# A change to a kernel

A Trainium2 kernel in raw Bass. Each change is traced through the code before it is run; then its result is given, and at the end why.

## The inputs

From the reference program:

~~~python
D_MODEL = 1024
BATCH = 1
SEQ = 256
DEPTH = 2
HEAD_DIM = 64
Q_BLOCK = 128
ROPE_THETA = 10000.0
NORM_EPS = 1e-6
A_HEADS = 8
A_KV_HEADS = 2
IDX_HEADS = 4
IDX_DIM = 64
DSA_TOPK = 256
B_HEADS = 8
B_KV_HEADS = 2
SWA_WINDOW = 128
C_HEADS = 8
C_KV_HEADS = 2
CMP_STRIDE = 16
CMP_LEN = 2 * CMP_STRIDE
CMP_HIDDEN = 128
SLC_BLOCK = 64
SLC_TOPN = 16
NSA_WINDOW = 512
D_HEADS = 8
Q_LORA = 256
KV_LORA = 128
NOPE_DIM = 64
ROPE_DIM = 32
V_DIM = 64
N_EVEN = (DEPTH + 1) // 2
N_ODD = DEPTH // 2
AB_SPLITS = (A_HEADS * HEAD_DIM, A_KV_HEADS * HEAD_DIM, A_KV_HEADS * HEAD_DIM, IDX_HEADS * IDX_DIM, IDX_DIM, IDX_HEADS, A_HEADS * HEAD_DIM, B_HEADS * HEAD_DIM, B_KV_HEADS * HEAD_DIM, B_KV_HEADS * HEAD_DIM, B_HEADS * HEAD_DIM)
AB_COLS = sum(AB_SPLITS)
AB_WIDTH = (A_HEADS + B_HEADS) * HEAD_DIM
CD_SPLITS = (C_HEADS * HEAD_DIM,) + (C_KV_HEADS * HEAD_DIM,) * 6 + (C_HEADS * 3, C_HEADS * HEAD_DIM, Q_LORA, KV_LORA, ROPE_DIM, D_HEADS * V_DIM)
DEPTH_2 = 1
N_MOD = 6
def setup_inputs(seed=0):
    out = dict(first_inputs(seed))
    for name, value in second_inputs(seed + 1).items():
        if name != "x":
            out[name + "_2"] = value
    return out
def setup_inputs(seed=0):
    import zlib
    import numpy as np
    out = dict(_drawn_inputs(seed))
    spreads = {}
    factors = {'a_qk_norm': 8.0,
     'a_kidx_norm': 3.982,
     'b_qk_norm': 8.0,
     'b_sinks': 64.0,
     'cd_norm': 4.69,
     'c_q_norm': 8.0,
     'c_k_norm': 8.0,
     'c_cmp_pe': 4.367,
     'd_q_lat_norm': 8.0,
     'd_kv_lat_norm': 7.853,
     'd_nope_norm': 8.0,
     'd_rope_norm': 8.0,
     'norm1_g_2': 40.739,
     'lambda_q1_2': 8.0,
     'lambda_k1_2': 8.0,
     'lambda_q2_2': 3.318,
     'lambda_k2_2': 8.0,
     'subln_g_2': 200.0,
     'pool_scale_2': 4.389,
     'norm2_g_2': 24.718,
     'b_router_group_2': 44.443,
     'b_router_expert_2': 48.363,
     'final_g_2': 25.505}
    for name, (base, spread) in spreads.items():
        noise = np.random.default_rng([zlib.crc32(name.encode()), seed]).standard_normal(out[name].shape)
        drawn = base * np.exp(spread * noise) if base else spread * noise
        out[name] = jnp.asarray(drawn.astype(out[name].dtype))
    for name, factor in factors.items():
        out[name] = (out[name] * factor).astype(out[name].dtype)
    return out
~~~

## The kernel

This version passes the check below. Parts that the changes do not touch are left out, as marked.

~~~python
import math
from contextlib import ExitStack
import numpy as np
import concourse.bass as bass
from concourse import mybir
P = 128
D = 1024
SEQ = 256
NT = SEQ // P
KD = D // P
HD = 64
NEG = -1.0e30
# ... lines 13 to 16 left out
NE = 32
FC = 4
CAP = 32
QUADS = NE // 4
SLOTS = 6
SLOT = 4096
# ... lines 23 to 35 left out
def columns(order):
    at, out = 0, {}
    for name, _, n in order:
# ... lines 39 to 43 left out
CONST_SIZES = [("ident", P), ("before", P), ("iota", CAP), ("cos64", NT * 64), ("sin64", NT * 64), ("cos32", NT * 32),
# ... lines 45 to 64 left out
def build(nc, x, ab_w, ab_out_w, cd_w, cmp_w1, cmp_w2, uq_w, ukv_w, cd_out_w, ada_w, ada_b, in_w, pool_mt, pool_w,
# ... lines 66 to 69 left out
    with ctx:
# ... lines 71 to 73 left out
        stage_of, before_stage = {}, {}
        def stages(suffix, adds):
            at = 0
            for tag, n in adds:
                stage_of[tag + suffix], before_stage[tag + suffix] = "all" + suffix, at
# ... lines 79 to 81 left out
                         ("cdm", 4, 2, 2), ("e1x", 4, 2, 2), ("eq", 4, 2, 2), ("em", 4, 2, 2), ("mx", 4, 2, 2)]
        stages("_T", [s[0:2] for s in turned_stages])
        stages("_Ta", [(s[0], s[2]) for s in turned_stages])
        stages("_Tv", [(s[0], s[3]) for s in turned_stages])
# ... lines 86 to 91 stand in the diff
            name = stage_of.get(name, name)
            if name not in made:
                made[name] = ctx.enter_context(nc.semaphore("s_" + name))
            return made[name]
        ring = [sb(f"ring{i}", [P, SLOT]) for i in range(SLOTS)]
        X = sb("X", [P, NT, D])
        hT = sb("hT", [P, KD, SEQ])
        Y = sb("Y", [P, NT, AB_N])
        MOD = sb("MOD", [P, 6, D])
# ... lines 101 to 105 left out
        SMB = sb("SMB", [P, SM_N])
# ... lines 107 to 109 left out
        st = sb("st", [P, 64])
        st2 = sb("st2", [P, 64])
        rs = sb("rs", [P, 64])
# ... lines 113 to 128 left out
        WT = sb("WT", [P, NT, NE])
        banks = ctx.enter_context(nc.psum_tensor("banks", [P, 8, 512], F32))
        bank = [banks[:, i, :] for i in range(8)]
        MK = sb("MK", [P, NT, NE])
        PM = sb("PM", [P, NT, NE])
# ... lines 134 to 143 left out
        ident = const("ident")
        scrA = PB[:, :, :].rearrange("p a n -> p (a n)")
        scrB = PTB[:, :, :, :].rearrange("p a b n -> p (a b n)")
        mod_flat = MOD[:, :, :].rearrange("p a n -> p (a n)")
# ... lines 148 to 174 left out
        HID = qt_flat[0:64, 2304:2560]
        HG = qt_flat[:, 2560:2688]
        ones = qt_flat[:, 2688:2816]
        YE = qt_flat[:, 2816:3840]
# ... lines 179 to 184 stand in the diff
        def add_cols(tag, w, total, some=None, k=KD):
            for c in range(*(some or (0, -(-total // 512)))):
                n = min(512, total - 512 * c)
                chunks.append((f"{tag}{c}", [(0, k * n, k, rows(w, k)[:, :, 512 * c:512 * c + n])],
# ... lines 189 to 202 left out
        half, first = KD // 2 * AB_WIDTHS[0], rows(ab_w, KD)[:, :, 0:AB_WIDTHS[0]]
# ... lines 204 to 231 left out
        index = {c[0]: i for i, c in enumerate(chunks)}
# ... lines 233 to 236 left out
        for i, c in enumerate(chunks):
# ... lines 238 to 247 left out
        def eslot(j):
            return (E0 + j) % SLOTS
# ... lines 250 to 278 left out
        def last_quad(q):
            return isinstance(q, int) and q == QUADS - 1
# ... lines 281 to 325 left out
        def _(sp):
            def load_x(t):
                sp.dma_start(X[:, t, :], x[t * P:(t + 1) * P, :]).then_inc(sem(f"ld_x{t}"), 16)
# ... lines 329 to 331 left out
            off, n, k, src = first_rows
            sp.dma_start(ring[0][:, off:off + n].rearrange("p (k n) -> p k n", k=k), src).then_inc(sem("ld_first"), 16)
            for i, (name, parts, _) in enumerate(chunks):
# ... lines 335 to 341 left out
                for off, n, k, src in parts:
                    dst = ring[i % SLOTS][:, off:off + n].rearrange("p (k n) -> p k n", k=k)
                    sp.dma_start(dst, src).then_inc(sem(f"slot{i % SLOTS}"), 16)
# ... lines 345 to 356 left out
            def load_expert(j, e):
                k = KD if j % 3 < 2 else FC
                sp.dma_start(ring[eslot(j)][:, :].rearrange("p (k n) -> p k n", k=k), srcs[j % 3](e))\
                  .then_inc(sem(f"slot{eslot(j)}"), 16)
# ... lines 361 to 380 left out
            sp.dma_start(extra[:, :].unsqueeze(1), down2[:, 3:4, :]).then_inc(sem("ahead2"), 16)
# ... lines 382 to 389 left out
            sp.dma_start(SMB[:, KD:KD + D].unsqueeze(1), down2[:, 2:3, :]).then_inc(sem("ahead2"), 16)
# ... lines 391 to 402 left out
            sp.dma_start(X[:, :, :], down2[:, 0:2, :]).then_inc(sem("ahead2"), 16)
            def load_pairs(slot_free):
# ... lines 405 to 410 left out
                with sp.Fori(2, NE // 2 - 1) as i:
# ... lines 412 to 417 left out
                for j in (2, 3, 4, 5):
                    slot_free(j, NE - 4 + j // 3)
                    load_expert(j, NE - 2 + j // 3)
            def load_gathered(j, e, freed_by):
                sp.wait_ge(*upto("g_down" if j % 3 == 2 else "g_gu", freed_by + 1))
                if e % 4 == 2 and j % 3 == 0:
                    load_third_gate(e)
                else:
                    load_expert(j, e)
            def dense_free(j, e):
                if j % 3 < 2:
# ... lines 429 to 434 stand in the diff
                for j in range(3):
                    load_gathered(j, 4, 0)
                load_gathered(5, 3, 1)
                load_gathered(3, 5, 1)
# ... lines 439 to 441 left out
                for e in range(6, NE - 2):
                    for j in range(1 if e == 6 else 0, 3):
                        once_in_four = e % 2 == 0 and j == 0
                        load_gathered(3 * (e % 2) + j, e, e - 4 if once_in_four else e - 2)
                for e in (NE - 2, NE - 1):
                    for j in range(2):
                        load_gathered(3 * (e % 2) + j, e, e - 4 if e % 2 == 0 and j == 0 else e - 2)
# ... lines 449 to 464 stand in the diff
                 ("cdq0", 16, 8), ("kc", 32, 2), ("cdq1", 24, 8), ("dh0", 0, 24), ("dh1", 24, 24), ("e10", 0, 1), ("e11", 1, 1),
                 ("esub0", 0, 4), ("esub1", 4, 4), ("moe0", 0, 1), ("moe1", 1, 1),
                 ("fin0", 0, 1), ("fin1", 1, 1)]
        ROOT = {r[0]: i + 1 for i, r in enumerate(ROOTS)}
        @block.gpsimd
        def _(pool):
            pool.memset(mhalf[:, :], -0.5).then_inc(sem("half"), 1)
            pool.wait_ge(*upto("half", 1))
            for n, (name, a, k) in enumerate(ROOTS):
                r = N_CMP if name == "kc" else P
                pool.wait_ge(*upto("ms", n + 1))
                pool.tensor_tensor(rs[0:r, a:a + k], st2[0:r, a:a + k], mhalf[0:r, a:a + k], ALU.pow)\
                    .then_inc(sem("root"), 1)
                if name == "dh1":
                    for t in range(NT):
# ... lines 480 to 482 left out
                        pool.tensor_tensor(q3, q3, small("gain_dq").unsqueeze(1).to_broadcast([P, 8, 96]), ALU.mult)\
                            .then_inc(sem("l_gain"), 1)
                        pool.tensor_tensor(k3[:, :, 0:64], k3[:, :, 0:64],
                                           small("gain_dk").unsqueeze(1).to_broadcast([P, 8, 64]), ALU.mult)\
                            .then_inc(sem("l_gain"), 1)
        @block.scalar
        def _(act):
            def sumsq(src, dst, name, scratch):
                act.activation(scratch, src, ACT.Square, accum_out=dst).then_inc(sem(name), 1)
            def turned_last(t, half):
                act.wait_ge(*upto("mx_T", 2 * t + half + 1))
                act.activation(hT[:, 4 * half:4 * half + 4, t * P:(t + 1) * P],
                               bank[half][:, :].rearrange("p (k n) -> p k n", k=4), ACT.Copy)\
                   .then_inc(sem("mx_Tv" if half else "mx_Ta"), 1)
            def last_squares(t, c):
                n = 2 * t + c
                act.wait_ge(*upto("wout_x", 2 * c + t + 1))
                act.activation(part((1024, 1536, 2816, 3328)[n], 512)[:, 0, :], X[:, t, 512 * c:512 * c + 512], ACT.Square, scale=1.0 / 32,
                               accum_out=st[:, n:n + 1]).then_inc(sem("moe_ss"), 1)
            def turned_rows(tag, t, col=None):
                act.wait_ge(*upto(tag + "_T", 2 * t + 1))
                ts = slice(t * P, (t + 1) * P)
                if col is None:
                    act.activation(hT[:, 0:4, ts], bank[4 + 2 * t][:, :].rearrange("p (k n) -> p k n", k=4), ACT.Copy)\
# ... lines 507 to 509 left out
                for k in range(4):
                    ins = act.activation(hT[:, k, ts], bank[4 + 2 * t][:, k * P:(k + 1) * P], ACT.Copy,
                                         scale=SMB[:, a + k:a + k + 1])
                ins.then_inc(sem(tag + "_Ta"), 1)
            def evac_cols(tag, total, own=None):
                for c in range(-(-total // 512)):
                    n = min(512, total - 512 * c)
                    act.wait_ge(*upto(tag + "_mm", 2 * c + 1))
                    act.activation(Y[:, 0, 512 * c:512 * c + n], win_bank(c, 0)[:, 0:n], ACT.Copy)\
# ... lines 519 to 528 left out
            def exp_unit(u):
# ... lines 530 to 534 left out
                scale = 96 ** -0.5 if kind == "D" else 0.125
# ... lines 536 to 541 left out
            def evac_PT(u):
# ... lines 543 to 547 left out
                act.activation(PTB[:, u % 2, 0:nb, :], banks[:, b:b + nb, :], ACT.Copy).then_inc(sem("ptA"), 1)
# ... lines 549 to 567 left out
            act.wait_ge(*upto("root", ROOT["ab1"]))
# ... lines 569 to 578 left out
            def query_squares(c, t, squares):
                act.wait_ge(*upto("abin_mm", 2 * c + t + 1))
                act.activation(squares, bank[t][:, :], ACT.Square, scale=token_root(t)).then_inc(sem("ab_sq"), 1)
                take_ab(c, t)
            for t in range(NT):
                act.wait_ge(*upto("abin_mm", t + 1))
                act.activation(scrA[:, 512 + 64 * t:576 + 64 * t], bank[t][:, AB["ki"]:AB["ki"] + 64], ACT.Square,
                               scale=token_root(t), accum_out=st[:, 32 * t:32 * t + 1])
# ... lines 587 to 596 left out
            act.activation(QT[:, 10:12, :], bank[4][:, :], ACT.Copy).then_inc(sem("abi_Ta"), 1)
            act.wait_ge(*upto("abi_T", 2))
            act.activation(QT[:, 12, :], bank[5][:, 0:256], ACT.Copy).then_inc(sem("abi_Ta"), 1)
# ... lines 600 to 604 left out
            act.wait_ge(*upto("ms", ROOT["abk1"]))
# ... lines 606 to 608 left out
            act.activation(QT[:, 8:10, :], bank[4][:, :], ACT.Copy).then_inc(sem("abB_Ta"), 1)
            for i in range(2):
                act.wait_ge(*upto("abB_T", 2 + i))
                act.activation(QT[:, 4 + 2 * i:6 + 2 * i, :], bank[5 + i][:, :], ACT.Copy).then_inc(sem("abB_Ta"), 1)
# ... lines 613 to 615 left out
            def turned_queries():
                for i in range(2):
                    act.wait_ge(*upto("abA_T", 1 + i))
                    act.activation(QT[:, 2 * i:2 * i + 2, :], bank[4 + 2 * i][:, :], ACT.Copy).then_inc(sem("abA_Ta"), 1)
# ... lines 620 to 648 left out
            act.activation(tmp[:, 0:128], bank[5][:, 0:128], ACT.Copy).then_inc(sem("cmp_c"), 1)
# ... lines 650 to 660 left out
            for half in range(2):
                act.wait_ge(*upto("ukv_mm", half + 1))
                b3 = bank[2 + half][:, :].rearrange("p (h d) -> p h d", h=4)
                act.activation(Dk[:, 0, :].rearrange("p (h d) -> p h d", h=8)[:, 4 * half:4 * half + 4, 0:64],
                               b3[:, :, 0:64], ACT.Copy).then_inc(sem("d_a"), 1)
                act.activation(Dv[:, 0, 256 * half:256 * half + 256].rearrange("p (h d) -> p h d", h=4),
                               b3[:, :, 64:128], ACT.Copy).then_inc(sem("d_a"), 1)
# ... lines 668 to 670 left out
            act.activation(Dq[0][:, 0:512], bank[7][:, :], ACT.Copy).then_inc(sem("d_a"), 1)
            act.wait_ge(*upto("uq_mm", 2))
            for t in range(NT):
                act.activation(Dq[t][:, 512:768], bank[2][:, 256 * t:256 * t + 256], ACT.Copy).then_inc(sem("d_a"), 1)
# ... lines 675 to 686 left out
            act.activation(QT[:, 4:6, :], bank[4][:, :], ACT.Copy).then_inc(sem("cdc_Ta"), 1)
            act.wait_ge(*upto("cdc_T", 3))
            act.activation(QT[:, 2:4, :], bank[7][:, :], ACT.Copy).then_inc(sem("cdc_Ta"), 1)
# ... lines 690 to 699 left out
            def turned_compressed():
                for t in range(NT):
                    act.wait_ge(*upto("c_T", t + 1))
                    act.activation(scrB[:, P * t:P * t + P], bank[4 + t][:, 0:P], ACT.Copy).then_inc(sem("c_Ta"), 1)
# ... lines 704 to 727 left out
            for j in range(0, 4, 2):
                act.wait_ge(*upto("eq_T", j + 1))
                act.activation(QT[:, 2 * j:2 * j + 2, :], bank[4 + j % 4][:, :], ACT.Copy).then_inc(sem("eq_Ta"), 1)
# ... lines 731 to 756 left out
            act.wait_ge(*upto("g_x", 1))
            act.activation(XG[:, 0:4, :], bank[0][:, :].rearrange("p (k n) -> p k n", k=4), ACT.Copy)\
# ... lines 759 to 764 left out
            def silu_gates(e, first=False):
                for c in range(FC):
                    act.wait_ge(*upto("gu_mm", e * FC + (c + 1)))
                    if c == 0 and not first:
                        act.wait_ge(*upto("hid", e * FC))
                    act.activation(sig[:, c, :], bank[c][:, 0:SEQ], ACT.Silu).then_inc(sem("hid_e"), 1)
            def take_tokens(q, half):
                act.wait_ge(*upto("g_x", 2 * q + half + 1))
                act.wait_ge(*upto("g_gu", 4 * q))
                act.activation(XG[:, 4 * half:4 * half + 4, :],
                               bank[3 * half][:, :].rearrange("p (k n) -> p k n", k=4), ACT.Copy).then_inc(sem("g_xc"), 1)
# ... lines 776 to 780 left out
            def take_hidden(e):
                act.wait_ge(*upto("g_ht", e + 1))
                if e > 0:
                    act.wait_ge(*upto("g_down", e))
                act.activation(HG, hidden_psum(e // 4)[:, 0:128], ACT.Copy).then_inc(sem("g_hc"), 1)
            act.wait_ge(*upto("flag", 1))
            crowded = act.value_load(crowd[0:1, 0:1], min_val=0, max_val=1)
            with act.If(crowded == 0):
                for e in range(NE):
                    gathered_silu(e)
                    take_hidden(e)
                    if e % 4 == 3 and e // 4 + 1 < QUADS:
                        for half in range(2):
# ... lines 794 to 800 stand in the diff
                    silu_gates(e)
                for t in range(NT):
                    act.wait_ge(*upto("res", t + 1))
                    squares_of_x("fin", t)
        @block.vector
        def _(v):
            count = {}
            def go(ins, name):
                ins.then_inc(sem(name), 1)
                count[name] = count.get(name, 0) + 1
            def link(ins, name="dve"):
                go(ins, name)
                v.wait_ge(*upto(name, count[name]))
            roots = [0]
            def means(k, scale, rws=P, a=0, eps=EPS):
                go(v.tensor_scalar(st2[0:rws, a:a + k], st[0:rws, a:a + k], scale, eps, ALU.mult, ALU.add), "ms")
            def rooted():
                roots[0] += 1
                v.wait_ge(*upto("root", roots[0]))
            def root(k, scale, rws=P):
                means(k, scale, rws)
                rooted()
            def turned_rows(tag, t, col=None):
                v.wait_ge(*upto(tag + "_T", 2 * t + 2))
                dst = hT[:, 4:8, t * P:(t + 1) * P]
                src = bank[5 + 2 * t][:, :].rearrange("p (k n) -> p k n", k=4)
                if col is None:
                    go(v.tensor_copy(dst, src), tag + "_Tv")
                else:
                    a = SM[col][0]
                    go(v.tensor_tensor(dst, src, bc_dim(SMB[:, a + 4:a + 8], 4, P), ALU.mult), tag + "_Tv")
# ... lines 832 to 836 left out
            def scale_x(name, t, rows_=None):
# ... lines 838 to 840 left out
                if rows_ is None:
                    go(v.tensor_scalar(Y[:, t, 0:D], X[:, t, :], rs[:, t:t + 1], None, ALU.mult), name + "_xn")
                else:
                    go(v.scalar_tensor_tensor(out=Y[:, t, 0:D], in0=Y[:, t, 0:D], scalar=rs[:, t:t + 1],
                                              in1=MOD[:, rows_[1], :], op0=ALU.mult, op1=ALU.add), name + "_xn")
            def add_x(tag, j, gate=None, scale=None):
                product = part(0, 512)[:, 0, :] if tag == "wout" else tmp[:, :]
                c, t = j // 2, j % 2
                cols = slice(512 * c, 512 * c + 512)
                v.wait_ge(*upto(tag + "_mm", j + 1))
                src = bank[j % 4][:, :]
                if gate is not None:
                    link(v.tensor_tensor(product, src, MOD[:, gate, cols], ALU.mult))
                    src = product
                link(v.tensor_tensor(X[:, t, cols], X[:, t, cols], src, ALU.add), tag + "_x")
# ... lines 856 to 861 left out
            def add_and_norm(tag, name, turned, gate=None, rows_=None, col=None, beside=lambda n: None):
                scale = None if rows_ is None else rows_[0]
# ... lines 864 to 893 left out
            def max_unit(u):
# ... lines 895 to 898 left out
                scale = 96 ** -0.5 if kind == "D" else 0.125
# ... lines 900 to 971 left out
            def weigh(c, ks=range(KD)):
# ... lines 973 to 977 left out
                acc = ada_acc(c)
# ... lines 979 to 985 left out
            def ada(c):
                v.wait_ge(*upto("ada_s", c + 1))
                v.wait_ge(*upto("ld_b", 16 if c < 7 else 32 if c < 10 else 48))
                cols = mod_flat[:, 512 * c:512 * c + 512]
# ... lines 990 to 1004 left out
            def latent_norm(t):
# ... lines 1006 to 1010 left out
                v.wait_ge(*upto("dve", count["dve"]))
# ... lines 1012 to 1047 left out
            def rooted_heads(z, n, at, gains):
# ... lines 1049 to 1053 left out
                v.wait_ge(*upto("dve", count["dve"]))
# ... lines 1055 to 1091 left out
            def index_sum(t):
                K, wi, work = P * (t + 1), Y[:, t, AB["wi"]:AB["wi"] + 4], index_scores(t)
                v.wait_ge(*upto("idx_r", 2 * t + 2))
                for h in range(4):
                    src = index_relu(t, h % 2)[:, h // 2, :]
# ... lines 1097 to 1393 left out
            def place(t):
                v.wait_ge(*upto("place", t + 1))
                link(v.tensor_tensor(PM[:, t, :], PM[:, t, :], bank[2][:, NE * t:NE * t + NE], ALU.add))
                v.tensor_tensor(SEL[:, t, :].rearrange("p (s n) -> p s n", s=4),
                                const("iota").unsqueeze(1).to_broadcast([P, 4, CAP]),
                                PM[:, t, 0:4].unsqueeze(2).to_broadcast([P, 4, CAP]), ALU.is_equal).then_inc(sem("g_sel"), 1)
# ... lines 1400 to 1417 left out
            def add_experts(t):
                v.wait_ge(*upto("gated", 2 * t + 2))
                v.tensor_tensor(X[:, t, :], X[:, t, :], yacc[t], ALU.add).then_inc(sem("res"), 1)
            def dense_experts():
# ... lines 1422 to 1429 left out
                for b in range(4):
                    v.tensor_copy(X[:, b // 2, 512 * (b % 2):512 * (b % 2) + 512], bank[4 + b][:, :]).then_inc(sem("x_back"), 1)
                for t in range(NT):
                    v.memset(yacc[t], 0.0).then_inc(sem("yz"), 1)
                v.wait_ge(*upto("yz", NT))
                v.wait_ge(*upto("x_back", 4))
                with v.Fori(0, NE) as e:
                    for c in range(FC):
                        v.wait_ge(*upto("hid_e", e * FC + (c + 1)))
                        v.tensor_tensor(hid[:, c, :], sig[:, c, :], bank[c][:, SEQ:2 * SEQ], ALU.mult).then_inc(sem("hid"), 1)
                    v.wait_ge(*upto("down_mm", e + 1))
                    for j in range(4):
                        t, c = j // 2, j % 2
                        a = yacc[t][:, 512 * c:512 * c + 512]
                        v.scalar_tensor_tensor(out=a, in0=bank[4 + j][:, :], scalar=WT[:, t, bass.ds(e, 1)], in1=a,
                                               op0=ALU.mult, op1=ALU.add).then_inc(sem("acc"), 1)
                v.wait_ge(*upto("acc", 4 * NE))
            def quad(a, q):
                return a[:, :, 4 * q:4 * q + 4].unsqueeze(3).to_broadcast([P, NT, 4, CAP])
            def by_expert(a):
                return a.rearrange("p t (s n) -> p t s n", s=4)
            def select(q):
                v.wait_ge(*upto("g_x", 2 * q))
                v.wait_ge(*upto("g_sw", q))
                v.tensor_tensor(by_expert(SEL), iota.unsqueeze(1).unsqueeze(1).to_broadcast([P, NT, 4, CAP]), quad(PM, q),
                                ALU.is_equal).then_inc(sem("g_sel"), 1)
            def spread(q):
                v.wait_ge(*upto("g_sel", q + 2))
                if q > 0:
                    v.wait_ge(*upto("g_swt", q))
                v.tensor_tensor(by_expert(SW), by_expert(SEL), quad(WT, q), ALU.mult).then_inc(sem("g_sw"), 1)
            def hidden(e):
                v.wait_ge(*upto("g_sig", e + 1))
# ... lines 1463 to 1468 stand in the diff
                if s == 0 and e > 0:
                    v.wait_ge(*upto("g_add", e // 4))
                for c in range(4):
                    ins = v.tensor_tensor(YE[CAP * s:CAP * s + CAP, 256 * c:256 * c + 256], bank[2][CAP * c:CAP * c + CAP, 0:256],
                                          MOD[CAP * s:CAP * s + CAP, 5, 256 * c:256 * c + 256], ALU.mult)
                ins.then_inc(sem("g_ye"), 1)
            def turned(q):
                v.wait_ge(*upto("g_swt", q + 1))
                if q > 0:
                    v.wait_ge(*upto("g_add", q))
                v.tensor_copy(SWT, bank[0][:, 0:256].rearrange("p (t n) -> p t n", t=NT)).then_inc(sem("g_swc"), 1)
            link(v.tensor_reduce(st[:, 0:1], bank[2][:, 2 * NE:3 * NE], AX.X, ALU.max))
            go(v.tensor_scalar(crowd[:, :], st[:, 0:1], CAP + 0.5, None, ALU.is_gt), "flag")
            go(v.tensor_scalar(rt[:, :, 4, 8:10], rt[:, :, 1, 8:25:16], -1.0, None, ALU.mult), "r_n")
            v.wait_ge(*upto("g_x", 2))
            go(v.tensor_copy(XG[:, 4:8, :], bank[3][:, :].rearrange("p (k n) -> p k n", k=4)), "g_xv")
            weights_of_experts()
            spread(0)
            v.wait_ge(*upto("flag", 1))
            crowded = v.value_load(crowd[0:1, 0:1], min_val=0, max_val=1)
# ... lines 1489 to 1513 stand in the diff
                    for c in range(2):
                        cols = slice(512 * c, 512 * c + 512)
                        v.tensor_tensor(yacc[t][:, cols], yacc[t][:, cols], MOD[:, 5, cols], ALU.mult)\
                         .then_inc(sem("gated"), 1)
                    add_experts(t)
                roots[0] -= NT
                for t in range(NT):
                    v.wait_ge(*upto("fin_ss", t + 1))
                    means(1, 1.0, a=t, eps=D * EPS)
                    rooted()
                    v.scalar_tensor_tensor(out=X[:, t, :], in0=X[:, t, :], scalar=rs[:, t:t + 1], in1=MOD[:, 0, :],
                                           op0=ALU.mult, op1=ALU.mult).then_inc(sem("out"), 2)
        @block.tensor
        def _(pe):
            def transposes(tag, srcs, before=lambda j: None):
                for j, pieces in enumerate(srcs):
# ... lines 1530 to 1533 left out
                    for src in pieces:
                        n = 1
                        for s in src.shape[1:]:
                            n *= s
                        ins = pe.transpose(bank[4 + j % 4][0:n, at:at + P], src, ident)
                        at += P
                    ins.then_inc(sem(tag + "_T"), 1)
            def turn_rows(tag, base, t, rows_=Y):
                for half in range(2):
                    for k in range(4):
                        a = base + 4 * half + k
                        ins = pe.transpose(bank[4 + 2 * t + half][:, k * P:(k + 1) * P], rows_[:, t, a:base + D:KD], ident)
# ... lines 1546 to 1840 left out
            latent_queries(bank[7][:, :], 0, slice(0, 512)).then_inc(sem("uq_mm"), 1)
            pe.wait_ge(*upto("d_a", 2))
            latent_queries(bank[2][:, 0:256], 0, slice(512, 768))
            latent_queries(bank[2][:, 256:512], 1, slice(512, 768)).then_inc(sem("uq_mm"), 1)
            pe.wait_ge(*upto("d_a", 4))
            latent_queries(bank[3][:, :], 1, slice(0, 512)).then_inc(sem("uq_mm"), 1)
# ... lines 1847 to 1868 left out
            def compressed():
                pe.wait_ge(*upto("vc_own", 1))
                for t in range(NT):
                    pe.wait_ge(*upto("c_exp", t + 1))
                    pe.transpose(bank[4 + t][:, 0:P], tmp[:, P * t:P * t + P], ident).then_inc(sem("c_T"), 1)
# ... lines 1874 to 2012 left out
            def expert(e, s, i, first):
# ... lines 2014 to 2016 left out
                for c in range(FC):
                    if not first:
                        pe.wait_ge(*upto("hid", e * FC + (c - 3)))
# ... lines 2020 to 2025 left out
                if not first:
                    pe.wait_ge(*upto("acc", e * 4))
                for c in range(FC):
                    pe.wait_ge(*upto("hid", e * FC + (c + 1)))
# ... lines 2030 to 2035 left out
            def place_first():
                pe.wait_ge(*upto("mk", 1))
                pe.matmul(bank[2][:, 0:NE], before, MK[:, 0, :], start=True, stop=True).then_inc(sem("place"), 1)
            def count_first():
                pe.wait_ge(*upto("ones", 2))
                pe.wait_ge(*upto("g_sel", 1))
                pe.matmul(bank[2][:, NE:2 * NE], ones, MK[:, 0, :], start=True, stop=False)
                pe.matmul(bank[2][:, 2 * NE:3 * NE], ones, MK[:, 0, :], start=False, stop=False)
            def place_second():
                pe.wait_ge(*upto("mk", 2))
                pe.matmul(bank[2][:, NE:2 * NE], before, MK[:, 1, :], start=False, stop=False)
                pe.matmul(bank[2][:, 2 * NE:3 * NE], ones, MK[:, 1, :], start=False, stop=True).then_inc(sem("place"), 1)
            def gather(q, half):
                pe.wait_ge(*upto("g_sel", q + 2))
                if half == 0:
                    pe.wait_ge(*upto("g_swc", q))
                for k in range(4):
                    for t in range(NT):
                        ins = pe.matmul(bank[3 * half][:, P * k:P * k + P], chunk_rows(t, 4 * half + k), SEL[:, t, :],
                                        start=(t == 0), stop=(t == NT - 1))
                ins.then_inc(sem("g_x"), 1)
            def gate_up(q, s):
                e, last = expert_of(q, s)
# ... lines 2059 to 2063 left out
                def strip(k, j):
                    wk = (wg, wu)[j // 2](k).rearrange("p (f c) -> p f c", c=FC)
                    return pe.matmul(bank[1][CAP * j:CAP * j + CAP, 0:256], XG[:, k, CAP * s:CAP * s + CAP],
                                     wk[:, :, 2 * (j % 2):2 * (j % 2) + 2], start=(k == 0), stop=(k == KD - 1))
                gathered_landed(pe, q, s, 0)
                if last:
                    for k in range(KD):
                        for j in range(2):
                            strip(k, j)
                    gathered_landed(pe, q, s, 1)
                    for k in range(KD):
                        for j in range(2, 4):
                            ins = strip(k, j)
                else:
                    gathered_landed(pe, q, s, 1)
                    for k in range(KD):
                        if first_quad(q) and s == 0 and k == 4:
                            pe.wait_ge(*upto("g_xv", 1))
                        for j in range(4):
                            ins = strip(k, j)
                ins.then_inc(sem("g_gu"), 1)
            def turn_hidden(q, s):
                e, last = expert_of(q, s)
                pe.wait_ge(*upto("g_hid", e + 1))
                if last_quad(q):
                    pe.wait_ge(*upto("g_hc", e))
                elif not (first_quad(q) and s == 0):
                    pe.wait_ge(*upto("g_ye", e))
                for j in range(2):
                    ins = pe.matmul(hidden_psum(q)[:, 64 * j:64 * j + 64], HID[:, j:256:2], ident[0:64, 0:64],
                                    start=True, stop=True)
                ins.then_inc(sem("g_ht"), 1)
            def down(q, s):
                e, last = expert_of(q, s)
                if not last:
                    gathered_landed(pe, q, s, 2)
                pe.wait_ge(*upto("g_hc", e + 1))
                if last_quad(q):
# ... lines 2102 to 2109 stand in the diff
                                        wd(c)[:, 256 * n:256 * n + 256], start=(c == 0), stop=(c == FC - 1))
                ins.then_inc(sem("g_down"), 1)
            def turn_spread(q):
                pe.wait_ge(*upto("g_sw", q + 1))
                pe.wait_ge(*upto("g_xc", q * 2 + 1))
# ... lines 2115 to 2130 stand in the diff
                    if t == 0 and half == 1:
                        pe.wait_ge(*upto("logits", 2))
                    for k in range(4):
                        ins = pe.matmul(bank[3 * half][:, P * k:P * k + P], chunk_rows(t, 4 * half + k), SEL[:, t, :],
                                        start=(t == 0 and k == 0), stop=(t == NT - 1 and k == 3))
                    if t == NT - 1:
                        ins.then_inc(sem("g_x"), 1)
            def four_experts(q):
                for s in range(4):
                    if not (last_quad(q) and s == 3):
                        gate_up(q, s)
                    if s == 0:
                        if not first_quad(q):
                            add_outputs(q - 1)
# ... lines 2145 to 2153 stand in the diff
            count_first()
            gather_first(0)
            place_second()
            keep_residual(1, 1).then_inc(sem("x_in"), 1)
            gather_first(1)
            pe.wait_ge(*upto("flag", 1))
            crowded = pe.value_load(crowd[0:1, 0:1], min_val=0, max_val=1)
            with pe.If(crowded == 0):
                four_experts(0)
# ... lines 2163 to 2169 stand in the diff
                for b in range(4, 8):
                    pe.matmul(bank[b][:, :], identb[:, :], zerob[:, :], start=False, stop=True).then_inc(sem("x_closed"), 1)
                for t in range(NT):
                    for half in range(2):
                        if t > 0:
                            pe.wait_ge(*upto("h_back", half + 1))
                        for k in range(4):
                            ins = pe.transpose(bank[half][:, k * P:(k + 1) * P], chunk_rows(t, 4 * half + k), ident)
                        ins.then_inc(sem("h_again"), 1)
                pe.wait_ge(*upto("h_back", 4))
                pe.wait_ge(*upto("x_back", 4))
# ... lines 2181 to 2184 left out
                with pe.Fori(2, NE // 2) as i:
                    for s in range(2):
                        expert(i * 2 + s, s, i, False)
def shape_constants():
# ... lines 2189 to 2197 left out
    c = {"ident": np.eye(P, dtype=f), "rank": np.broadcast_to(8.0 - np.arange(8), (P, 8))}
# ... lines 2199 to 2210 left out
    c["iota"] = np.broadcast_to(np.arange(CAP), (P, CAP))
# ... lines 2212 to 2218 left out
    for g, w in enumerate((2, 4, 8, 16)):
# ... lines 2220 to 2272 left out
~~~

## The check

Each version is built for the chip and then run in the instruction-level simulator with its race detector on. The run must end, and the outputs must be finite and agree with the reference within bounds. A version can fail by a data race, a semaphore race, a deadlock, NaN or inf, wrong values, a read of memory that it has not written, or a refusal by the build. The simulator fills memory that was never written with NaN and refuses most reads of bytes that still belong to an earlier tile.

## Change 1, to the kernel above

~~~diff
--- before.py
+++ after.py
@@ -86,6 +86,9 @@
         stages("_mm", [("abin", 12), ("about", 4), ("cdin", 12), ("cdout", 4), ("win", 8), ("wout", 4)])
         stages("_Pa", [("abin", 6), ("cdin", 6), ("win", 4)])
         stages("_Pv", [("abin", 6), ("cdin", 6), ("win", 4)])
+        for dense, gathered in (("gated", "g_ye"), ("res", "g_add"), ("fin_ss", "sum_ss"), ("yz", "g_swc"),
+                                ("x_back", "g_hc"), ("acc", "g_ht")):
+            stage_of[dense] = gathered
         def upto(name, n):
             return sem(name), before_stage.get(name, 0) + n
         def sem(name):
@@ -179,6 +182,11 @@
         def spare(a):
             return Y[:, 0, 2048 + a:2304 + a].rearrange("p (t n) -> p t n", t=NT)
         SEL, SW, SWT = spare(0), spare(256), spare(512)
+        def last_home(t, i):
+            return Y[:, t, 256 * i:256 * i + 256]
+        SWA = [last_home(0, i).rearrange("p (t n) -> p t n", t=NT) for i in range(2)]
+        SWAT = [last_home(0, 2 + i).rearrange("p (t n) -> p t n", t=NT) for i in range(2)]
+        gate_strips, YA = last_home(1, 0), [last_home(1, 1 + i) for i in range(2)]
         chunks = []
         def rows(w, k):
             return w.rearrange("(p k) n -> p k n", k=k)
@@ -429,6 +437,10 @@
                     sp.wait_ge(*upto("gu_mm", e * FC + FC))
                 else:
                     sp.wait_ge(*upto("down_mm", e + 1))
+            def store(t, c, made_by, n):
+                sp.wait_ge(*upto(made_by, n))
+                sp.dma_start(out[t * P:(t + 1) * P, 512 * c:512 * c + 512], X[:, t, 512 * c:512 * c + 512])\
+                  .then_inc(sem("st"), 16)
             sp.wait_ge(*upto("flag", 1))
             crowded = sp.value_load(crowd[0:1, 0:1], min_val=0, max_val=1)
             with sp.If(crowded == 0):
@@ -449,16 +461,17 @@
                 load_gathered(2, NE - 2, NE - 4)
                 sp.wait_ge(*upto("g_down", NE - 2))
                 down = srcs[2](NE - 1)
-                for half in range(2):
-                    sp.dma_start(ring[eslot(5)][:, 2048 * half:2048 * half + 2048].rearrange("p (k n) -> p k n", k=2),
-                                 down[:, 2 * half:2 * half + 2, :]).then_inc(sem(f"last_down{half}"), 16)
+                for c in range(FC):
+                    sp.dma_start(ring[eslot(5)][:, D * c:D * c + D].unsqueeze(1), down[:, c:c + 1, :])\
+                      .then_inc(sem(f"last_down{c}"), 16)
+                store(0, 0, "out", 1)
+                store(0, 1, "out_a", 1)
+                store(1, 0, "out", 2)
             with sp.Else():
                 load_pairs(dense_free)
-            for t in range(NT):
-                for c in range(2):
-                    sp.wait_ge(*upto("out", 2 * t + c + 1))
-                    sp.dma_start(out[t * P:(t + 1) * P, 512 * c:512 * c + 512], X[:, t, 512 * c:512 * c + 512])\
-                      .then_inc(sem("st"), 16)
+                for t in range(NT):
+                    for c in range(2):
+                        store(t, c, "out", 2 * t + c + 1)
             sp.wait_ge(*upto("st", 32 * NT))
         ROOTS = [("ab0", 60, 1), ("ab1", 61, 1), ("abi0", 0, 3), ("abi1", 32, 3), ("abk0", 3, 2), ("abk1", 35, 2),
                  ("abq0", 5, 8), ("abq1", 37, 8), ("aaq0", 13, 8), ("aaq1", 45, 8), ("cd0", 0, 1), ("cd1", 1, 1), ("cdl0", 0, 7), ("cdl1", 8, 7),
@@ -794,7 +807,14 @@
                             take_tokens(e // 4 + 1, half)
                 for b in range(4):
                     act.wait_ge(*upto("sums", b + 1))
+                    if b % 2 == 1:
+                        act.wait_ge(*upto("z", b))
                     sumsq(bank[4 + b][:, :], st[:, b:b + 1], "sum_ss", Y[:, b // 2, D + 512 * (b % 2):D + 512 * (b % 2) + 512])
+                for t in range(NT):
+                    act.wait_ge(*upto("root", ROOT[f"fin{t}"]))
+                    act.activation(X[:, t, 512:D], X[:, t, 512:D], ACT.Copy, scale=rs[:, t:t + 1]).then_inc(sem("out_a"), 1)
+                act.wait_ge(*upto("out_a", 2))
+                act.dma_start(out[P:2 * P, 512:D], X[:, 1, 512:D]).then_inc(sem("st"), 16)
             with act.Else():
                 silu_gates(0, True)
                 with act.Fori(1, NE) as e:
@@ -1463,6 +1483,26 @@
                 if e > 0:
                     v.wait_ge(*upto("g_ht", e))
                 v.tensor_tensor(HID, SIG, bank[1][64:128, 0:256], ALU.mult).then_inc(sem("g_hid"), 1)
+            def prepare_apart():
+                v.wait_ge(*upto("g_x", 2 * QUADS))
+                v.wait_ge(*upto("g_sel", QUADS + 1))
+                for i in range(2):
+                    a = CAP * (2 + i)
+                    v.tensor_tensor(by_expert(SWA[i]), SEL[:, :, a:a + CAP].unsqueeze(2).to_broadcast([P, NT, 4, CAP]),
+                                    WT[:, :, NE - 2 + i:NE - 1 + i].unsqueeze(3).to_broadcast([P, NT, 4, CAP]),
+                                    ALU.mult).then_inc(sem("g_sw"), 1)
+                for n in range(4):
+                    strip = slice(CAP * n, CAP * n + CAP)
+                    go(v.tensor_copy(gate_strips[strip, :], MOD[strip, 5, 256 * n:256 * n + 256]), "dve")
+            def turned_apart():
+                v.wait_ge(*upto("g_swt", QUADS + 1))
+                for i in range(2):
+                    src = bank[0][:, 256 - 256 * i:512 - 256 * i].rearrange("p (t n) -> p t n", t=NT)
+                    v.tensor_copy(SWAT[i], src).then_inc(sem("g_swc"), 1)
+            def outputs_apart(e):
+                v.wait_ge(*upto("g_down", e + 1))
+                v.wait_ge(*upto("dve", count["dve"]))
+                v.tensor_tensor(YA[e - NE + 2], bank[2][:, 0:256], gate_strips, ALU.mult).then_inc(sem("g_ye"), 1)
             def outputs(e):
                 s = e % 4
                 v.wait_ge(*upto("g_down", e + 1))
@@ -1489,25 +1529,45 @@
             with v.If(crowded == 0):
                 for e in range(NE):
                     q = e // 4
+                    if e == NE - 4:
+                        prepare_apart()
                     if e < NE - 1:
                         hidden(e)
                     if e == NE - 2:
                         hidden(NE - 1)
+                    if e >= NE - 2:
+                        outputs_apart(e)
+                        continue
                     if e % 4 == 0:
                         turned(q)
                         if q + 1 < QUADS:
                             select(q + 1)
                             spread(q + 1)
                     outputs(e)
-                for t in range(NT):
+                    if e == NE - 3:
+                        turned_apart()
+                def final_mean(t):
                     o = slice(2 * t, 2 * t + 1)
                     v.wait_ge(*upto("sum_ss", 2 * t + 2))
                     go(v.tensor_scalar(st2[:, t:t + 1], st[:, o], st[:, 2 * t + 1:2 * t + 2], D * EPS, ALU.add, ALU.add), "ms")
+                def final_gain(t, c):
+                    cols = slice(512 * c, 512 * c + 512)
+                    v.wait_ge(*upto("sums", 2 * t + c + 1))
+                    if c == 0:
+                        v.wait_ge(*upto("sum_ss", 2 * t + 1))
+                    go(v.tensor_tensor(X[:, t, cols], bank[4 + 2 * t + c][:, :], MOD[:, 0, cols], ALU.mult), "z")
+                def final_scale(t):
                     rooted()
-                    for c in range(2):
-                        cols = slice(512 * c, 512 * c + 512)
-                        v.scalar_tensor_tensor(out=X[:, t, cols], in0=bank[4 + 2 * t + c][:, :], scalar=rs[:, t:t + 1],
-                                               in1=MOD[:, 0, cols], op0=ALU.mult, op1=ALU.mult).then_inc(sem("out"), 1)
+                    v.wait_ge(*upto("z", 2 * t + 2))
+                    v.tensor_scalar(X[:, t, 0:512], X[:, t, 0:512], rs[:, t:t + 1], None, ALU.mult).then_inc(sem("out"), 1)
+                final_gain(0, 1)
+                final_gain(0, 0)
+                final_gain(1, 1)
+                final_mean(0)
+                final_gain(1, 0)
+                final_scale(0)
+                final_mean(1)
+                final_scale(1)
             with v.Else():
                 dense_experts()
                 for t in range(NT):
@@ -2102,8 +2162,8 @@
                     pe.wait_ge(*upto("g_ye", e))
                 wd = gathered_weight(q, s, 2)
                 for c in range(FC):
-                    if last and c % 2 == 0:
-                        pe.wait_ge(*upto(f"last_down{c // 2}", 16))
+                    if last:
+                        pe.wait_ge(*upto(f"last_down{c}", 16))
                     a = 64 * (c % 2) + CAP * (c // 2)
                     for n in range(4):
                         ins = pe.matmul(bank[2][CAP * n:CAP * n + CAP, 0:256], HG[:, a:a + CAP],
@@ -2115,16 +2175,41 @@
                 for t in range(NT):
                     ins = pe.transpose(bank[0][:, P * t:P * t + P], SW[:, t, :], ident)
                 ins.then_inc(sem("g_swt"), 1)
-            def add_outputs(q, last=False):
+            def turn_apart():
+                pe.wait_ge(*upto("g_swc", QUADS))
+                pe.wait_ge(*upto("g_sw", QUADS + 2))
+                for i in range(2):
+                    for t in range(NT):
+                        a = 256 - 256 * i + P * t
+                        ins = pe.transpose(bank[0][:, a:a + P], SWA[i][:, t, :], ident)
+                ins.then_inc(sem("g_swt"), 1)
+            def add_outputs(q):
                 pe.wait_ge(*upto("g_swc", q + 1))
                 pe.wait_ge(*upto("g_ye", q * 4 + 4))
                 for j in range(4):
                     ins = pe.matmul(bank[4 + j][:, :], SWT[:, j // 2, :], YE[:, 512 * (j % 2):512 * (j % 2) + 512],
-                                    start=False, stop=last)
-                    if last:
-                        ins.then_inc(sem("sums"), 1)
-                if not last:
-                    ins.then_inc(sem("g_add"), 1)
+                                    start=False, stop=False)
+                ins.then_inc(sem("g_add"), 1)
+            def add_two_experts():
+                pe.wait_ge(*upto("g_swc", QUADS))
+                pe.wait_ge(*upto("g_ye", NE - 2))
+                for j in range(4):
+                    ins = pe.matmul(bank[4 + j][:, :], SWT[0:64, j // 2, :], YE[0:64, 512 * (j % 2):512 * (j % 2) + 512],
+                                    start=False, stop=False)
+                ins.then_inc(sem("added"), 1)
+            def add_apart(i):
+                pe.wait_ge(*upto("g_swc", QUADS + 1 + i))
+                pe.wait_ge(*upto("g_ye", NE - 1 + i))
+                for turn, order in enumerate((((0, 1), (1, 0), (2, 1), (3, 0)), ((0, 0), (2, 0), (1, 1), (3, 1)))):
+                    pe.wait_ge(*upto("added", 1 + 2 * i + turn))
+                    for n, t in order:
+                        strip = slice(CAP * n, CAP * n + CAP)
+                        ins = pe.matmul(bank[4 + 2 * t + n // 2][:, 256 * (n % 2):256 * (n % 2) + 256], SWAT[i][strip, t, :],
+                                        YA[i][strip, :], start=False, stop=(i, turn) == (1, 1))
+                        if (i, turn) == (1, 1):
+                            ins.then_inc(sem("sums"), 1)
+                    if (i, turn) != (1, 1):
+                        ins.then_inc(sem("added"), 1)
             def gather_first(t):
                 pe.wait_ge(*upto("g_sel", t + 1))
                 for half in range(2):
@@ -2145,9 +2230,15 @@
                         turn_spread(q)
                     elif s < 3 and not last_quad(q):
                         gather(q + 1, s - 1)
+                    elif s == 1:
+                        turn_apart()
+                    elif s == 2:
+                        add_two_experts()
                     turn_hidden(q, s)
                     if last_quad(q) and s == 2:
                         gate_up(q, 3)
+                    if last_quad(q) and s == 3:
+                        add_apart(0)
                     down(q, s)
             place_first()
             route(1)
@@ -2163,7 +2254,7 @@
                 with pe.Fori(1, QUADS - 1) as q:
                     four_experts(q)
                 four_experts(QUADS - 1)
-                add_outputs(QUADS - 1, last=True)
+                add_apart(1)
             with pe.Else():
                 pe.wait_ge(*upto("g_xc", 1))
                 pe.wait_ge(*upto("g_xv", 1))
~~~

### Trace

1. Hunks in order.
- H1: six dense-branch semaphore names become aliases of gathered ones through `stage_of`.
- H2: views `SWA`, `SWAT` in `Y[:, 0, 0:1024]`; `gate_strips`, `YA` in `Y[:, 1, 0:768]`.
- H3: `store` helper on SP.
- H4: last down weight in four DMAs (`last_down0..3`); three stores in the If, four in the Else.
- H5: ACT waits on `z`, scales `X[:, t, 512:D]` (`out_a`), issues the fourth store.
- H6: `prepare_apart`, `turned_apart`, `outputs_apart` on DVE.
- H7: DVE loop calls them; final stage split into `final_mean`, `final_gain`, `final_scale`.
- H8: `down` waits per chunk.
- H9: `turn_apart`, `add_two_experts`, `add_apart` on PE; banks 0, 4..7; `added`, `sums`.
- H10, H11: their calls; `add_apart(1)` replaces the last `add_outputs`.

2. Aliases. `before_stage.get(name, 0)` gives 0 for them. All printed uses of the dense names sit in the Else branches, and the gathered names in the If branches. Only one branch runs, so each count starts at 0 in either. Semaphores: six saved, five added (`last_down2`, `last_down3`, `z`, `out_a`, `added`).

3. Counts in the last quad (q=7).
- `g_sw`: `spread(0..7)` give 8, `prepare_apart` two more; `turn_apart` waits 10.
- `g_swt`: `turn_spread(0..7)` give 8, `turn_apart` the ninth; `turned_apart` waits 9.
- `g_swc`: `turned(0..7)` give 8, `turned_apart` 9 and 10; `add_apart(i)` waits 9+i.
- `g_ye`: `outputs(0..29)` give 30, `outputs_apart` 31 and 32; waits are 30, 31, 32.
- `added`: 1 from `add_two_experts`, then 2, 3, 4; waits 1+2i+turn = 1, 2, 3, 4.
- `g_x` = 16: 2 from `gather_first`, 14 from gathers 1..7. `g_sel` = 9.
All agree.

4. Deadlock? PE order: gate_up(28), add_outputs(6), turn_spread(7), turn_hidden, down(28); gate_up(29), turn_apart, turn_hidden, down(29); gate_up(30), add_two_experts, turn_hidden(30), gate_up(31), down(30); turn_hidden(31), add_apart(0), down(31), add_apart(1). DVE order: prepare_apart, hidden(28), turned(7), outputs(28), hidden(29), outputs(29), turned_apart, hidden(30), hidden(31), outputs_apart(30), outputs_apart(31).
`prepare_apart` needs gathers issued in quad 6. `turn_apart` needs `turned(7)`, which needs `g_swt` 8 and `g_add` 7, both earlier on PE. At s=3, turn_hidden(31) precedes add_apart(0); it needs hidden(31) and `g_hc` 31, neither of which depends on add_apart. `outputs_apart(30)` needs down(30), already issued. No cycle forms.

5. Overwriting `Y[:, :, 0:1024]`. `chunk_rows` is left out. If it reads these bytes, its last gathered readers are covered by `v.wait_ge(*upto("g_x", 2 * QUADS))`, which precedes all later DVE writes. `SEL` is read after the `g_sel` 9 wait. ACT scratch starts at column 1024 and `spare` at 2048, both disjoint from the new views. `gate_strips` is read after the `dve` count wait in `outputs_apart`. Its copies have one SBUF input each, with matching partitions.

6. Bank 0 and bank 2. `turn_apart` overwrites bank 0 after `turned(7)` finished (`g_swc` 8); `take_tokens(7, 0)` was covered by `g_xc` 15 in `turn_spread(7)`. i=0 lands at columns 256:512 and i=1 at 0:256, matching `256 - 256 * i` in `turned_apart`. down(31) waits `g_ye` 31, so `outputs_apart(30)` has read bank 2 by then. `outputs_apart` has one PSUM input, which is legal.

7. Values. `SWAT[i][32n+slot, t, token]` holds selection times weight, repeated for each strip n. `YA[i]` strip n holds columns 256n.. of the expert output. The destination is bank `4+2t+n//2`, columns `256*(n%2)`, which is the layout of `add_outputs`. Both turns together cover all eight (n, t) pairs. `add_two_experts` uses rows 0:64, experts 28 and 29.

8. Row tiles. The Trainium skill, PSUM — Partial Sum Buffer, states that different row tiles may not write one bank at once. Turn 0 writes (0,1)→6, (1,0)→4, (2,1)→7, (3,0)→5. Turn 1 writes (0,0)→4, (2,0)→5, (1,1)→6, (3,1)→7. Banks are distinct within a turn, and the `added` waits separate the turns. `add_two_experts` follows add_outputs(6) through `g_swc` 8, since `turned(7)` waits `g_add` 7. Row positions 0/32/64/96 are the allowed ones.

9. `sums`. The last turn increments for banks 4, 5, 6, 7 in that order, so `sums` b+1 means bank 4+b is complete. The Trainium skill, TensorE: Matmul & The Clock Gate, states that matmuls end in program order. Each bank gets `stop=True` on its final write, on half its columns; the PSUM page says the last flag has no hardware effect.

10. ACT and DVE on one bank? The PSUM page counts two readers on one bank as a collision.
- Bank 4: ACT reads first; `final_gain(0, 0)` waits `sum_ss` 1.
- Bank 5: `final_gain(0, 1)` gives z=1; ACT b=1 waits z≥1.
- Bank 6: `final_gain(1, 0)` waits `sum_ss` 3.
- Bank 7: `final_gain(1, 1)` is the third `z`; ACT b=3 waits z≥3.
Every bank is serialised. Cycle check: z=2 needs `sum_ss` 1, which needs only `sums` 1. z=3 needs `sums` 4. `final_mean(0)` needs `sum_ss` 2, which needs z=1. `final_mean(1)` needs `sum_ss` 4, which needs z=3.

11. ACT's in-place scale of `X[:, t, 512:D]`. It waits only on `root` for fin t. Is the DVE write ordered before it? For t=0, the write is `final_gain(0, 1)`, z=1; ACT itself waited z≥1 at b=1. For t=1 the write is z=3, awaited at b=3. `rs[:, t]` is covered by the `root` wait. DVE scales only columns 0:512, after `z` 2 (includes `final_gain(0, 0)`) and `z` 4 (`final_gain(1, 0)`). The engines touch disjoint columns.

12. Roots. `ms` order stays fin0 then fin1, with two `go(..., "ms")` and two `rooted()` at trace time, so `roots[0] -= NT` in the Else still holds. `count["z"]` is unused there. The added `dve` increments are counted inside the If; the printed Else lines wait on no `dve` count, though part of `dense_experts` is left out.

13. Stores. SP: (0,0) after `out` 1, (0,1) after `out_a` 1, (1,0) after `out` 2. ACT: (1,1) after `out_a` 2. Four increments of 16 give 64 = `32 * NT`, and only the full total is awaited, so sharing `st` between two queues is unambiguous. In the Else, `out` rises by 2 per tile and waits 1..4 are as before. Each `last_down{c}` has one DMA covering columns `D*c` on, matching the former layout.

14. Weighing. No fault is established in the printed lines. The riskiest new accesses are the DVE and ACT reads of banks 4..7, closed by `act.wait_ge(*upto("z", b))` and `v.wait_ge(*upto("sum_ss", 2 * t + 1))`, and the row-tiled writes, closed by the `added` waits. Remaining risk lies in a race or semaphore report around these, or in the partial `stop`. The forecast is that the version passes.

Verdict before the run: it passes the check (chance of passing: 72 in 100).

### Result

The version passed the check. It also gave the right result on a Trainium2 chip.

## Why change 1 passed

A near version failed with a data race:

~~~text
PsumBankConflict: PSUM bank conflict (core 0): Activation READ(banks) and the earlier DVE READ(banks) both use PSUM bank 4, partitions 0-31, and nothing orders them: the earlier instruction is DVE instruction #863 and engine Activation is only synchronized with DVE instructions through #862.
Prior Instruction I-3044 : DVE TensorTensor wait:S[s_sums]>=1 out=[dt.float32@X_set:[[2048, 128], [1, 512]]] in=[dt.float32@banks_set+2048:[[4096, 128], [1, 512]], dt.float32@MOD_set:[[6144, 128], [1, 512]]] op=AluOpType.mult  update:S[s_z]++1
[cut]
~~~

From that version to this one:

~~~diff
--- before.py
+++ after.py
@@ -808,8 +808,9 @@
                 for b in range(4):
                     act.wait_ge(*upto("sums", b + 1))
+                    if b % 2 == 1:
+                        act.wait_ge(*upto("z", b))
                     sumsq(bank[4 + b][:, :], st[:, b:b + 1], "sum_ss", Y[:, b // 2, D + 512 * (b % 2):D + 512 * (b % 2) + 512])
                 for t in range(NT):
                     act.wait_ge(*upto("root", ROOT[f"fin{t}"]))
-                    act.wait_ge(*upto("z", 2 * t + 2))
                     act.activation(X[:, t, 512:D], X[:, t, 512:D], ACT.Copy, scale=rs[:, t:t + 1]).then_inc(sem("out_a"), 1)
                 act.wait_ge(*upto("out_a", 2))
@@ -1553,14 +1554,16 @@
                     cols = slice(512 * c, 512 * c + 512)
                     v.wait_ge(*upto("sums", 2 * t + c + 1))
+                    if c == 0:
+                        v.wait_ge(*upto("sum_ss", 2 * t + 1))
                     go(v.tensor_tensor(X[:, t, cols], bank[4 + 2 * t + c][:, :], MOD[:, 0, cols], ALU.mult), "z")
                 def final_scale(t):
                     rooted()
-                    v.wait_ge(*upto("z", 2 * t + 1))
+                    v.wait_ge(*upto("z", 2 * t + 2))
                     v.tensor_scalar(X[:, t, 0:512], X[:, t, 0:512], rs[:, t:t + 1], None, ALU.mult).then_inc(sem("out"), 1)
+                final_gain(0, 1)
                 final_gain(0, 0)
-                final_gain(0, 1)
+                final_gain(1, 1)
+                final_mean(0)
                 final_gain(1, 0)
-                final_mean(0)
-                final_gain(1, 1)
                 final_scale(0)
                 final_mean(1)
~~~

The weakest place is the final stage, where two engines now read banks 4 to 7 as `sums` rises: `sumsq` on ACT and `final_gain` on DVE. The deciding rule comes from the Trainium skill, PSUM — Partial Sum Buffer: two engines on one bank and quadrant at once collide, readers included, and can get wrong data.

The near version held both readers behind `sums` alone. Its message shows this: a DVE TensorTensor with `wait:S[s_sums]>=1` that updates `s_z`, which is `final_gain(0, 0)` on bank 4, against an Activation read of the same bank, which the cut message does not print; the only ACT read of bank 4 at that stage of the printed code is `sumsq` at b=0. The kernel before the change was protected by `v.wait_ge(*upto("sum_ss", 2 * t + 2))` ahead of the DVE reads.

This version gives each bank a first reader. On banks 4 and 6 ACT goes first: `v.wait_ge(*upto("sum_ss", 2 * t + 1))` waits for 1 and 3. On banks 5 and 7 DVE goes first: `act.wait_ge(*upto("z", b))` waits for 1 and 3, and the new call order makes `final_gain(0, 1)` the first `z` and `final_gain(1, 1)` the third. Those same waits cover the DVE writes that ACT later scales in `X[:, t, 512:D]`, so the dropped ACT wait on `z` is not needed. Column half 0 is now written by `z` 2 and 4, hence `2 * t + 2` in `final_scale`.

The trace in hindsight. Step 10 decided it: it named the reader-against-reader rule and closed banks 4 to 7 one by one with the `sum_ss` and `z` waits that the near version lacked; its message reports the gap on bank 4. Step 5 rested on the left-out `chunk_rows`, step 12 on the left-out part of `dense_experts`. The simulator pass settles the doubt in step 14 about a race or semaphore report and about the partial `stop`; the chip run gave right values. No printed result shows that the Else branch ran, so the aliases of step 2 and the doubt of step 12 stay open for that branch.

To carry over. When a change lets ScalarE and VectorE read the same PSUM bank and quadrant after one producer semaphore, check for each bank that one reader is ordered after the other, for instance by a wait on the completion count of the other. After reordering the calls, recount which increment belongs to which bank.
